# A change to a kernel

A Trainium2 kernel in raw Bass. Each change is traced through the code before it is run; then its result is given, and at the end why.

## The inputs

From the reference program:

~~~python
D_MODEL = 2048
BATCH = 1
SEQ = 256
DEPTH = 1
MLA_HEADS = 8
MLA_Q_RANK = 768
MLA_KV_RANK = 512
MLA_NOPE = 128
MLA_ROPE = 64
MLA_V = 128
ROPE_THETA = 10000.0
Q_BLOCK = 128
NSA_HEADS = 8
NSA_GROUPS = 2
NSA_HPG = NSA_HEADS // NSA_GROUPS
NSA_DK = 192
NSA_DV = 128
CMP_LEN = 32
CMP_STRIDE = 16
CMP_HIDDEN = 256
SLC_LEN = 64
SLC_TOPN = 16
WINDOW = 512
N_BRANCH = 3
NSA_Q_BLOCK = 64
REL_BUCKETS = 32
REL_MAX_DIST = 128
D_FF = 5632
EPS = 1e-6
MIX_WIDTH = MLA_HEADS * MLA_V + NSA_HEADS * NSA_DV
IN_SPLITS = (
    MLA_Q_RANK,
    MLA_KV_RANK,
    MLA_ROPE,
    NSA_HEADS * NSA_DK,
    N_BRANCH * NSA_GROUPS * NSA_DK,
    N_BRANCH * NSA_GROUPS * NSA_DV,
    NSA_HEADS * N_BRANCH,
)
D_IN = sum(IN_SPLITS)
kernel_name = 'hybrid_mla_nsa_macaron_adaln'
_drawn_inputs = setup_inputs
def setup_inputs(seed: int = 0) -> dict:
    key = jax.random.key(seed)
    keys = iter(jax.random.split(key, 40))
    L, D = DEPTH, D_MODEL
    def nrm(shape, s=1.0):
        return jax.random.normal(next(keys), shape, jnp.float32) * s
    def w(shape, fan_in, s=1.0):
        return nrm(shape, s * fan_in ** -0.5)
    def gain(shape):
        return 1.0 + nrm(shape, 0.02)
    return {
        'x': nrm((BATCH, SEQ, D)),
        'c': nrm((BATCH, D)),
        'w_ada': w((L, D, 9 * D), D, 0.5),
        'b_ada': nrm((L, 9 * D), 0.02),
        'norm_ffn1': gain((L, D)),
        'w1_gate': w((L, D, D_FF), D),
        'w1_up': w((L, D, D_FF), D),
        'w1_down': w((L, D_FF, D), D_FF),
        'norm_mix': gain((L, D)),
        'w_in': w((L, D, D_IN), D),
        'mla_q_norm': gain((L, MLA_Q_RANK)),
        'w_uq': w((L, MLA_Q_RANK, MLA_HEADS * (MLA_NOPE + MLA_ROPE)), MLA_Q_RANK),
        'mla_kv_norm': gain((L, MLA_KV_RANK)),
        'w_ukv': w((L, MLA_KV_RANK, MLA_HEADS * (MLA_NOPE + MLA_V)), MLA_KV_RANK),
        'pe_cmp_k': nrm((L, CMP_LEN, NSA_DK), 0.1),
        'w_cmp_k1': w((L, CMP_LEN * NSA_DK, CMP_HIDDEN), CMP_LEN * NSA_DK),
        'w_cmp_k2': w((L, CMP_HIDDEN, NSA_DK), CMP_HIDDEN),
        'pe_cmp_v': nrm((L, CMP_LEN, NSA_DV), 0.1),
        'w_cmp_v1': w((L, CMP_LEN * NSA_DV, CMP_HIDDEN), CMP_LEN * NSA_DV),
        'w_cmp_v2': w((L, CMP_HIDDEN, NSA_DV), CMP_HIDDEN),
        'rel_bias': nrm((REL_BUCKETS, NSA_HEADS), 0.1),
        'w_out': w((L, MIX_WIDTH, D), MIX_WIDTH),
        'norm_ffn2': gain((L, D)),
        'w2_gate': w((L, D, D_FF), D),
        'w2_up': w((L, D, D_FF), D),
        'w2_down': w((L, D_FF, D), D_FF),
        'norm_final': gain((D,)),
    }
def setup_inputs(seed=0):
    import zlib
    import numpy as np
    out = dict(_drawn_inputs(seed))
    spreads = {}
    factors = {'b_ada': 3.779,
     'norm_ffn1': 8.0,
     'norm_mix': 8.0,
     'mla_q_norm': 8.0,
     'mla_kv_norm': 8.0,
     'pe_cmp_k': 8.0,
     'w_cmp_k1': 3.644,
     'w_cmp_k2': 3.633,
     'pe_cmp_v': 40.092,
     'rel_bias': 24.502,
     'norm_ffn2': 23.001,
     'norm_final': 8.504}
    for name, (base, spread) in spreads.items():
        noise = np.random.default_rng([zlib.crc32(name.encode()), seed]).standard_normal(out[name].shape)
        drawn = base * np.exp(spread * noise) if base else spread * noise
        out[name] = __import__('jax').numpy.asarray(drawn.astype(out[name].dtype))
    for name, factor in factors.items():
        out[name] = (out[name] * factor).astype(out[name].dtype)
    return out
~~~

## The kernel

This version passes the check below. Parts that the changes do not touch are left out, as marked.

~~~python
from contextlib import ExitStack
import numpy as np
import concourse.bass as bass
from concourse import mybir
P = 128
F32 = mybir.dt.float32
F32R = mybir.dt.float32r
ALU = mybir.AluOpType
ACT = mybir.ActivationFunctionType
AX = mybir.AxisListType
D, SEQ, FF = 2048, 256, 5632
TT = SEQ // P
# ... lines 13 to 15 left out
Q_RANK, KV_RANK, ROPE, NOPE, VD = 768, 512, 64, 128, 128
HEADS = 8
DK = NOPE + ROPE
GROUPS, HPG = 2, 4
CMP_LEN, CMP_STRIDE, CMP_HID = 32, 16, 256
N_CMP = (SEQ - CMP_LEN) // CMP_STRIDE + 1
# ... lines 22 to 25 left out
CMP_IN_REACH = [min(N_CMP, ((t + 1) * P - CMP_LEN) // CMP_STRIDE + 1) for t in range(TT)]
C_Q, C_KV, C_KR = 0, Q_RANK, Q_RANK + KV_RANK
C_NQ = C_KR + ROPE
C_NK = C_NQ + HEADS * DK
C_NV = C_NK + 3 * GROUPS * DK
C_NG = C_NV + 3 * GROUPS * VD
# ... lines 32 to 38 left out
STAGES = {"gu0": (FF // CW, KD), "dn0": (D // CW, KF // 2), "win": (D_IN // CW + 1, KD // 2),
          "uq": (HEADS * DK // CW, Q_RANK // P // 2), "ukv": (HEADS * 2 * P // CW, KV_RANK // P // 2),
          "wout": (D // CW, KD // 2), "gu1": (FF // CW, KD), "dn1": (D // CW, KF // 2)}
def slot_of(stage, j, last):
    if stage in ("uq", "ukv"):
# ... lines 44 to 62 left out
def count_chunks():
# ... lines 64 to 68 left out
    for stage, u, accs in where:
        of[stage, u] = [(q + e, a) for e, a in enumerate(accs)]
        q += len(accs)
    assert q == ADA_CHUNKS
    before, steps, uses, last, step = {}, {}, [0, 0], [None, None], 0
# ... lines 74 to 133 left out
def rope_table():
    inv = np.float32(10000.0) ** (-np.arange(0, ROPE, 2, dtype=np.float32) / np.float32(ROPE))
    ang = np.arange(SEQ, dtype=np.float32)[:, None] * inv[None, :]
    both = np.stack([np.cos(ang), np.sin(ang)], 1).astype(np.float32)
    return np.ascontiguousarray(both.reshape(TT, P, 2, ROPE // 2).transpose(1, 0, 2, 3))
def decoder_layer(nc, x, c, w_ada, b_ada, norm_ffn1, w1_gate, w1_up, w1_down, norm_mix, w_in,
# ... lines 140 to 155 left out
    with ExitStack() as ctx:
        def sb(name, shape, dt=F32, within=ctx):
            return within.enter_context(nc.sbuf_tensor(name, shape, dt))
        def sem(name):
            return ctx.enter_context(nc.semaphore(name))
        ident = sb("ident", [P, P])
# ... lines 162 to 178 left out
        with ExitStack() as s:
            rope_tmp = sb("rope_tmp", [P, 4, HEADS // 2 * ROPE // 2], within=s)
# ... lines 181 to 192 left out
        with ExitStack() as s:
            cqT = [sb(f"cqT_{n}", [P, 6, SEQ], F32R, within=s) for n in ("hi", "lo")]
            with ExitStack() as s2:
                ckvT = [sb(f"ckvT_{n}", [P, 4, SEQ], F32R, within=s2) for n in ("hi", "lo")]
            with ExitStack() as s2:
                probsT = sb("probsT", [P, 2, 3 * P], within=s2)
            ckv_hold = sb("ckv_hold", [P, 2, 4 * SEQ], within=s)
            bias = sb("bias_toeplitz", [P, HEADS + 1, SEQ], within=s)
            krT = sb("krT", [P, SEQ], within=s)
            rope_sb = sb("rope_sb", [P, TT, 2, ROPE // 2], within=s)
            row_max = sb("row_max", [P, 24, 2], within=s)
            neg_max = sb("neg_max", [P, 24, 2], within=s)
            row_sum = sb("row_sum", [P, 24, 2], within=s)
        h_hold = sb("h_hold", [P, 2 * KD * SEQ])
        with ExitStack() as s:
            act_hi = sb("actT_hi", [P, KF, SEQ], F32R, within=s)
            act_lo = sb("actT_lo", [P, KF, SEQ], F32R, within=s)
        with ExitStack() as s:
            diag_r = sb("diag_rstd", [P, TT, P], within=s)
            bucket_sb = sb("bucket_sb", [BUCKETS + 1, 384], within=s)
            rel_sb = sb("rel_sb", [BUCKETS + 1, HEADS + 1], within=s)
            rev_sb = sb("rev_sb", [HEADS + 1, 384], within=s)
            v_rows = sb("v_rows", [NV, P], within=s)
        with ExitStack() as s:
            proj = sb("proj", [P, TT, D_IN], within=s)
            q_mla = sb("q_mla", [P, TT, HEADS * DK], within=s)
            kT128 = sb("kT128", [P, 6, SEQ], within=s)
            kT64 = sb("kT64", [P, 6, SEQ], within=s)
            v_cmp = sb("v_cmp", [P, GROUPS, HPG * VD], within=s)
# ... lines 222 to 233 stand in the diff
                w2k = sb("w2k", [P, 2, DK], within=s2)
            qkT = sb("qkT", [P, 2, 2 * SEQ], within=s)
            qrT = sb("qrT", [P, 2, SEQ], within=s)
        a_hold = sb("a_hold", [P, 2 * KF * SEQ])
        gates = sb("gates", [P, TT, HEADS * 3])
        coef = sb("coef", [P, 24, 2])
        cmp_stat = sb("cmp_stat", [P, 4, HEADS * TT])
        pe_sb = sb("pe_sb", [CMP_LEN, DK + VD])
        rstd_b = sb("rstd_b", [P, SEQ])
        x_sq = sb("x_sq", [P, TT, D // CW])
        cmp_p = norm_tmp
        o_nsa, o_mla = proj[:, :, 0:HEADS * VD], q_mla[:, :, 0:HEADS * VD]
        cmp_pT = kT128[:, 0:2, :]
        NSA = 2 * HEADS
        ps = ctx.enter_context(nc.psum_tensor("ps", [P, 8, CW], F32))
        T_BANK, ADA_BANK, MISC_BANK = 4, 6, 7
        raw_landed = [sem(f"raw_landed{s}") for s in range(RING)]
        hi_done, lo_done, mm_done = sem("hi_done"), sem("lo_done"), sem("mm_done")
        ada_landed = [sem(f"ada_landed{s}") for s in range(RING)]
        b_landed = [sem(f"b_landed{s}") for s in range(2)]
        acc_step = sem("acc_step")
        acc_turned, mod_done = sem("acc_turned"), sem("mod_done")
        const_landed, x_landed, rel_landed = sem("const_landed"), sem("x_landed"), sem("rel_landed")
        rel_set = sem("rel_set")
        ones_set, rows_set = sem("ones_set"), sem("rows_set")
        v_turned, v_done, silu_c_done = sem("v_turned"), sem("v_done"), sem("silu_c_done")
        rev_mm, rev_done, rev_stored = sem("rev_mm"), sem("rev_done"), sem("rev_stored")
        dve_step, pool_step = sem("dve_step"), sem("pool_step")
        gu = [{n: sem(f"{n}{f}") for n in ("silu_done", "prod_done", "prod_turned", "actT_hi_done",
                                          "actT_lo_done")} for f in range(2)]
        nrm = {n: {m: sem(f"{m}_{n}") for m in ("squares", "mean", "root", "xn_done", "turned", "tmp_done",
                                               "T_hi_done", "T_lo_done")}
               for n in ("ffn1", "mix", "ffn2", "mla", "o", "final")}
        gat = [{n: sem(f"{n}{f}") for n in ("diag_done", "gate_mm", "gate_b_done")} for f in range(3)]
        res = {n: {m: sem(f"{m}_{n}") for m in ("bank_read", "x_added")} for n in ("dn0", "wout", "dn1")}
        copied = {n: sem(f"copied_{n}") for n in ("win", "uq", "ukv")}
        A = {n: sem(n) for n in ("bias_landed", "kr_turned", "kr_copied",
                                 "q_turned", "qk_copied", "qr_copied", "scored", "maxed", "neg_done", "exped",
                                 "p_turned", "pT_copied", "pv_done", "o_done",
                                 "k_turned", "kT_copied", "kT64_copied", "v_turned_c", "pe_turned", "cmp_read",
                                 "kpe_done", "cw_used", "hid_done", "hid_turned", "hidT_copied",
# ... lines 275 to 281 stand in the diff
        NBANKS = {"ffn1": 1, "mix": 3, "ffn2": 2, "mla": 2, "o": 3}
        ROW_BANK = (MISC_BANK, T_BANK + 1)
        FINAL_PIECES = [(t, c) for t in range(TT) for c in range(D // CW)]
        KEY_BANK = (T_BANK, 2, T_BANK)
        SHIFT_OF = {"ffn1": 0, "mix": 3, "ffn2": 6}
        RSTD_USE = {"ffn1": 1, "mix": 2, "ffn2": 3}
        rstd_mm, rstd_b_done, shifted = sem("rstd_mm"), sem("rstd_b_done"), sem("shifted")
        def shift_col(n, k):
            c = SHIFT_OF[n] * KD + k
            return mod_cols[:, c:c + 1]
        ada_by_pe = sem("ada_by_pe")
        def ada_use(q, p):
            return 2 * q + p // RING + 1 + (CMP_PANELS // RING if q >= LATE else 0)
        tile_done = sem("tile_done")
        TILE_BASE, n_units = {}, 0
        for stage in ("dn0", "win", "wout", "dn1"):
            TILE_BASE[stage] = n_units
            n_units += STAGES[stage][0]
        def wait_products(eng, U, t):
            if t == 0 and U.stage in TILE_BASE:
                eng.wait_ge(tile_done, U.at(lambda u: TILE_BASE[U.stage] + u + 1))
            else:
                eng.wait_ge(mm_done, U.done(STAGES[U.stage][1] - 1))
        def ada_steps(U, e, n):
            return U.at(lambda u: ADA_STEPS[ADA_OF[U.stage, u][e][0]] + n)
        block = ctx.enter_context(nc.Block())
        @block.sync
        def _(sp):
# ... lines 310 to 377 left out
            small = [(Unit(stage, u), j, w) for stage, w in (("uq", w_uq_t), ("ukv", w_ukv_t))
# ... lines 379 to 383 left out
            for m in range(CMP_PANELS):
                l0 = m % 8 * 4
# ... lines 386 to 389 left out
                rows, src = [(P, k1[0:P]), (ROPE, k1[P:DK]), (P, v1)][m // 8]
                sp.dma_start(ada_raw[0:rows, m % RING, :].rearrange("p (l n) -> p l n", l=4),
                             src[:, l0:l0 + 4, :]).then_inc(ada_landed[m % RING], 16)
                if m == RING:
                    sp.wait_ge(mm_done, Unit("win", STAGES["win"][0] - 1).done(KD // 2 - 1))
                    sp.dma_start(rope_sb[:, :, :, :], rope_c).then_inc(A["rope_landed"], 16)
# ... lines 396 to 399 left out
            for i, (U, j, w) in enumerate(small[RING:]):
# ... lines 401 to 423 left out
            for i, (t, c) in enumerate(FINAL_PIECES):
                sp.wait_ge(final_done, i + 1)
                sl = slice(c * CW, (c + 1) * CW)
                sp.dma_start(out_t[:, t, sl], x_sb[:, t, sl]).then_inc(stored, 16)
            sp.wait_ge(stored, 16 * TT * (D // CW))
        @block.gpsimd
        def _(pool):
            pool.memset(b_row[:, :, :], 0.0).then_inc(rows_set, 1)
            pool.memset(ones[:, :], 1.0).then_inc(ones_set, 1)
            n_step = 0
            def rotate(t1, t2, cos, sin, tmp):
                nonlocal n_step
                for o, a, b in ((0, t1, cos), (1, t2, sin), (2, t1, sin), (3, t2, cos)):
                    pool.tensor_tensor(tmp[o], a, b, ALU.mult).then_inc(pool_step, 1)
                n_step += 4
                pool.wait_ge(pool_step, n_step)
                pool.tensor_tensor(t1, tmp[0], tmp[1], ALU.subtract).then_inc(pool_step, 1)
                pool.tensor_tensor(t2, tmp[2], tmp[3], ALU.add).then_inc(pool_step, 1)
                n_step += 2
                pool.wait_ge(pool_step, n_step)
            def round_lo(n, r, T, k):
                pool.wait_ge(nrm[n]["T_hi_done"], r + 1)
                pool.tensor_tensor(T[1][:, k:k + 2, :].rearrange("p k n -> p (k n)"), norm_tmp[:, r % 2, :],
                                   T[0][:, k:k + 2, :].rearrange("p k n -> p (k n)").bitcast(F32), ALU.subtract)\
                    .then_inc(nrm[n]["T_lo_done"], 1)
            for r in range(KD // 2):
                round_lo("ffn1", r, (hT_hi, hT_lo), 2 * r)
# ... lines 451 to 456 stand in the diff
            for r in range(5):
                round_lo("mla", r, cqT if r < 3 else ckvT, 2 * r if r < 3 else 2 * r - 6)
            half, hh = ROPE // 2, HEADS // 2
            pool.wait_ge(A["rope_landed"], 16)
            pool.wait_ge(mod_done, LATE)
            for t in range(TT):
                kr = proj[:, t, C_KR:C_KR + ROPE]
                rotate(kr[:, 0:half], kr[:, half:ROPE], rope_sb[:, t, 0, :], rope_sb[:, t, 1, :],
                       [rope_tmp[:, o, 0:half] for o in range(4)])
            pool.wait_ge(copied["uq"], 2 * STAGES["uq"][0])
            for t in range(TT):
                for h0 in (0, hh):
                    qr = q_mla[:, t, h0 * DK:(h0 + hh) * DK].rearrange("p (h d) -> p h d", h=hh)
                    cos, sin = (rope_sb[:, t, o, :].unsqueeze(1).broadcast_to([P, hh, half]) for o in range(2))
                    rotate(qr[:, :, NOPE:NOPE + half], qr[:, :, NOPE + half:DK], cos, sin,
                           [rope_tmp[:, o, :].rearrange("p (h d) -> p h d", h=hh) for o in range(4)])
        @block.tensor
        def _(pe):
            def three(bank, lhs_hi, lhs_lo, rhs_hi, rhs_lo, start, stop):
                pe.matmul(bank, lhs_hi, rhs_hi, start=start, stop=False)
                pe.matmul(bank, lhs_hi, rhs_lo, start=False, stop=False)
                return pe.matmul(bank, lhs_lo, rhs_hi, start=False, stop=stop)
            def panel(U, j, T, k, bank, first, last, width=CW, tile_ready=None):
                signal_tile = last and U.stage in TILE_BASE
                pe.wait_ge(lo_done, U.done(j))
                s = U.slot(j)
                for t in range(TT):
                    if tile_ready is not None:
                        tile_ready(t)
                    for kk in range(2):
                        mm = three(ps[:, bank + t, 0:width], T[0][:, k + kk, t * P:(t + 1) * P],
# ... lines 488 to 490 left out
                    if t == 0 and signal_tile:
                        mm.then_inc(tile_done, 1)
                mm.then_inc(mm_done, 1)
            def turn_ada(U, e):
# ... lines 495 to 499 left out
                for b in range(4):
                    mm = pe.transpose(ps[:, ADA_BANK, b * P:(b + 1) * P], acc[:, a, b * P:(b + 1) * P], ident[:, :])
                mm.then_inc(acc_turned, 1)
            def start_ada(q, after):
                for p in (1, 3, 5, 7):
                    pe.wait_ge(ada_landed[p % RING], q * 32 + 16 * (p // RING + 1))
                    for kk in range(2):
                        k = 2 * p + kk
                        mm = pe.matmul(ps[0:1, ROW_BANK[q % 2], :], silu_c[:, k:k + 1],
                                       ada_raw[:, p % RING, kk * CW:(kk + 1) * CW], start=k == 2, stop=k == KD - 1)
                    mm.then_inc(ada_by_pe, 1)
                    if p in after:
                        after[p]()
            def turn_norm(n, r, src):
# ... lines 514 to 520 left out
                for kk in range(2):
                    for t in range(TT):
                        dst = ps[:, T_BANK + r % nb, (kk * TT + t) * P:(kk * TT + t + 1) * P]
                        mm = pe.transpose(dst, src(2 * r + kk, t), ident[:, :])
                mm.then_inc(nrm[n]["turned"], 1)
            def x_tile(k, t):
                return x_sb[:, t, k * P:(k + 1) * P]
            def spread_rstd(n, bank):
                pe.wait_ge(nrm[n]["xn_done"], 1)
                for t in range(TT):
                    mm = pe.matmul(ps[:, bank, t * P:(t + 1) * P], ones[:, :], diag_r[:, t, :], start=True, stop=True)
                mm.then_inc(rstd_mm, 1)
# ... lines 533 to 536 left out
            def turn_products(f, U):
                pe.wait_ge(gu[f]["prod_done"], U.at(lambda u: 2 * u + 2))
                for b in range(2):
                    for kk in range(2):
                        for t in range(TT):
                            mm = pe.transpose(ps[:, T_BANK + b, (kk * TT + t) * P:(kk * TT + t + 1) * P],
                                              act_sg[:, t, (2 * b + kk) * P:(2 * b + kk + 1) * P], ident[:, :])
                    mm.then_inc(gu[f]["prod_turned"], 1)
# ... lines 545 to 587 left out
            pe.transpose(ps[:, MISC_BANK, 0:NV], v_rows[:, :], ident[0:NV, 0:NV]).then_inc(v_turned, 1)
# ... lines 589 to 647 left out
            def turn_keys(r):
                for i in range(2):
                    for t in range(TT):
                        k0 = C_NK + (2 * r + i) * DK
                        cols = slice(i * SEQ + t * P, i * SEQ + (t + 1) * P)
                        pe.transpose(ps[:, KEY_BANK[r], cols], proj[:, t, k0:k0 + P], ident[:, :])
                        mm = pe.transpose(ps[0:ROPE, KEY_BANK[r] + 1, cols], proj[:, t, k0 + P:k0 + DK], ident[:, :])
                mm.then_inc(A["k_turned"], 1)
            id32 = ident[0:CMP_LEN, 0:CMP_LEN]
            pe.transpose(ps[:, MISC_BANK, 0:32], pe_sb[:, 0:P], id32)
            pe.transpose(ps[0:ROPE, MISC_BANK, 32:64], pe_sb[:, P:DK], id32)
            pe.transpose(ps[:, MISC_BANK, 64:96], pe_sb[:, DK:DK + VD], id32).then_inc(A["pe_turned"], 1)
            pe.wait_ge(copied["win"], 2 * ((C_NV - 1) // CW + 1))
            pe.wait_ge(nrm["mix"]["tmp_done"], KD // 2)
            turn_keys(0)
            turn_keys(1)
            project_in(Unit("win", STAGES["win"][0] - 1), LAST_W)
            pe.wait_ge(A["kT_copied"], 2)
            pe.wait_ge(A["kT64_copied"], 2)
            turn_keys(2)
            pe.wait_ge(copied["win"], 2 * ((C_NV + GROUPS * VD - 1) // CW + 1))
            for g in range(GROUPS):
                for t in range(TT):
                    mm = pe.transpose(ps[:, 2, g * SEQ + t * P:g * SEQ + (t + 1) * P],
# ... lines 672 to 677 stand in the diff
                    pe.wait_ge(A["kpe_done"], (4, 8, 12)[which])
# ... lines 679 to 687 stand in the diff
                    if r == 0:
                        pe.wait_ge(A["kT_copied"], 3)
                        pe.wait_ge(A["kT64_copied"], 3)
                        pe.wait_ge(nrm["mla"]["xn_done"], 4)
                    c0 = C_Q if r < 3 else C_KV - 6 * P
                    turn_norm("mla", r, lambda k, t: proj[:, t, c0 + k * P:c0 + (k + 1) * P])
            n = GROUPS * N_CMP
# ... lines 695 to 703 stand in the diff
                pe.wait_ge(A["cmp_w_landed"], 32)
                for rows, c0 in ((P, 0), (ROPE, P)):
                    for i in range(2):
                        mm = pe.matmul(ps[0:rows, 5, c0 // 4:c0 // 4 + n], w2k[:, i, c0:c0 + rows], hidT[:, i, :],
                                       start=i == 0, stop=i == 1)
                mm.then_inc(A["kc_mm"], 1)
            def compressed_values():
                for g in range(GROUPS):
                    for h in range(HPG):
                        for i in range(2):
                            mm = pe.matmul(ps[32 * h:32 * h + N_CMP, 6 + g, h * VD:(h + 1) * VD],
                                           hidT[:, 2 + i, g * N_CMP:(g + 1) * N_CMP], w2v[:, i, :],
                                           start=i == 0, stop=i == 1)
                mm.then_inc(A["kc_mm"], 1)
            between_units = {("uq", 0): turn_hidden, ("uq", 1): compressed_keys, ("uq", 2): compressed_values}
            for stage, T, n0 in (("uq", cqT, 0), ("ukv", ckvT, 3)):
                for u in range(STAGES[stage][0]):
                    L = STAGES[stage][1]
                    b = 2 * ((u + (stage == "ukv")) % 2)
                    def tile_ready(t):
                        if u >= 2:
                            pe.wait_ge(copied[stage], 2 * (u - 2) + t + 1)
                        elif stage == "ukv":
                            pe.wait_ge(copied["uq"], 2 * (u + 1) + t + 1)
# ... lines 728 to 739 left out
            pe.wait_ge(A["hidT_copied"], 1)
            for t in range(TT):
                mm = pe.transpose(ps[:, T_BANK, t * P:(t + 1) * P], proj[:, t, C_KR - ROPE:C_KR + ROPE], ident[:, :])
            mm.then_inc(A["kr_turned"], 1)
            pe.wait_ge(A["kc_copied"], 2)
            pe.wait_ge(A["vc_copied"], 2 * HPG)
            pe.wait_ge(A["pads_set"], 3)
            def turn_q(u):
# ... lines 748 to 761 left out
                for t in range(TT):
                    cols = slice(t * P, (t + 1) * P)
                    cols2 = slice(SEQ + t * P, SEQ + (t + 1) * P)
                    if nsa:
                        q0 = C_NQ + h * DK
                        pe.transpose(ps[:, T_BANK, cols], proj[:, t, q0:q0 + NOPE], ident[:, :])
                        mm = pe.transpose(ps[:, T_BANK, cols2], proj[:, t, q0 + NOPE:q0 + NOPE + P], ident[:, :])
                    else:
                        pe.transpose(ps[:, T_BANK, cols], q_mla[:, t, h * DK:h * DK + NOPE], ident[:, :])
                        pe.transpose(ps[:, T_BANK, cols2], kv_mla[:, t, h * 2 * P:h * 2 * P + P], ident[:, :])
                        mm = pe.transpose(ps[:, T_BANK + 1, cols], q_mla[:, t, (h + 1) * DK - P:(h + 1) * DK], ident[:, :])
                mm.then_inc(A["q_turned"], 1)
            def score(u):
# ... lines 775 to 783 left out
                else:
                    pe.wait_ge(copied["ukv"], 2 * STAGES["ukv"][0])
                kx = (1 + u % 2) * GROUPS + h // HPG
                for t in range(TT):
# ... lines 788 to 792 left out
                    mm = pe.matmul(dst, q_rope, kT64[:, kx, 0:w] if nsa else krT[:, 0:w], start=False, stop=True)
                mm.then_inc(A["scored"], 1)
                if nsa and u % 2 == 0:
                    g = h // HPG
                    for t in range(TT):
                        dst = ps[:, 5, t * SEQ + h * 32:t * SEQ + h * 32 + N_CMP]
                        pe.matmul(dst, qkT[:, b, t * P:(t + 1) * P], kc128[:, g * N_CMP:(g + 1) * N_CMP],
                                  start=True, stop=False)
                        mm = pe.matmul(dst, qkT[:, b, SEQ + t * P:SEQ + (t + 1) * P],
                                       kc64[:, g * N_CMP:(g + 1) * N_CMP], start=False, stop=True)
                    mm.then_inc(A["cmp_scored"], 1)
            def turn_p(u):
# ... lines 805 to 809 left out
                for b in range(3):
                    mm = pe.transpose(ps[:, 6 + u % 2, b * P:(b + 1) * P], probs[:, u % 2, b * P:(b + 1) * P],
                                      ident[:, :])
                mm.then_inc(A["p_turned"], 1)
            def times_v(u):
# ... lines 815 to 817 left out
                for t in range(TT):
                    for kt in range(t + 1):
                        if u >= NSA:
                            v = kv_mla[:, kt, (u - NSA) * 2 * P + P:(u - NSA + 1) * 2 * P]
                        else:
                            kx = (1 + u % 2) * GROUPS + u // 2 // HPG
                            v = proj[:, kt, C_NV + kx * VD:C_NV + (kx + 1) * VD]
                        mm = pe.matmul(ps[:, u % 2, t * P:(t + 1) * P], probsT[:, u % 2, (t + kt) * P:(t + kt + 1) * P],
                                       v, start=kt == 0, stop=kt == t)
                mm.then_inc(A["pv_done"], 1)
            def turn_cmp():
                pe.wait_ge(A["qk_copied"], 2 * HEADS)
                pe.wait_ge(A["qr_copied"], HEADS)
                for t in range(TT):
                    pe.wait_ge(A["cmp_exped"], t + 1)
                    for g in range(GROUPS):
                        mm = pe.transpose(ps[:, T_BANK + t, g * P:(g + 1) * P], cmp_p[:, t, g * P:(g + 1) * P],
                                          ident[:, :])
                    mm.then_inc(A["cmp_turned"], 1)
            def cmp_times_v(t):
# ... lines 838 to 842 left out
                for g in range(GROUPS):
# ... lines 844 to 894 left out
        def _(act):
            def hi(U, j):
# ... lines 897 to 901 left out
                act.activation(part(U, w_hi, s), part(U, raw, s), ACT.Copy).then_inc(hi_done, 1)
            def silu(f, U):
                act.wait_ge(mm_done, U.done(KD - 2))
                for t in range(TT):
                    act.activation(act_sg[:, t, :], ps[:, t, :], ACT.Silu).then_inc(gu[f]["silu_done"], 1)
            def actT(f, U):
                for b in range(2):
                    act.wait_ge(gu[f]["prod_turned"], U.at(lambda u: 2 * u + b + 1))
                    at = U.at(lambda u: (4 * u + 2 * b) * SEQ)
                    act.activation(act_hi[:, :, :].rearrange("p k n -> p (k n)")[:, bass.ds(at, CW)],
                                   ps[:, T_BANK + b, :], ACT.Copy).then_inc(gu[f]["actT_hi_done"], 1)
# ... lines 913 to 925 left out
            def round_hi(n, r, T, k):
# ... lines 927 to 942 left out
                else:
                    ins = act.activation(T[:, k:k + 2, :].rearrange("p k n -> p (k n)"), src, ACT.Copy)
                ins.then_inc(nrm[n]["T_hi_done"], 1)
            def copy_rstd(n, bank):
                act.wait_ge(rstd_mm, RSTD_USE[n])
                act.activation(rstd_b[:, :], ps[:, bank, 0:SEQ], ACT.Copy).then_inc(rstd_b_done, 1)
            def gate_copy(f, c, dst, factor):
                act.wait_ge(gat[f]["gate_mm"], c + 1)
                act.activation(dst[:, c * CW:(c + 1) * CW], ps[:, MISC_BANK, :], ACT.Copy, scale=factor)\
                   .then_inc(gat[f]["gate_b_done"], 1)
            def copy_out(stage, U, dst, bank, width=CW):
                at = U.at(lambda u: u * CW)
                for t in range(TT):
                    wait_products(act, U, t)
                    act.activation(dst[:, t, bass.ds(at, width)], ps[:, bank + t, 0:width], ACT.Copy)\
                       .then_inc(copied[stage], 1)
            dma = act.dma_start
            dma(ident[:, :], ident_c).then_inc(const_landed, 16)
# ... lines 961 to 972 left out
            act.activation(silu_c[:, :], v_cols[:, VROWS["c"]:NV], ACT.Silu).then_inc(silu_c_done, 1)
# ... lines 974 to 1033 left out
                        copy_out("win", before(U), proj, 0)
            fresh_unit("mix", Unit("win", 0), 1, res["dn0"]["x_added"], Unit("dn0", D // CW - 1))
            for U in units(act, "win", 1, STAGES["win"][0] - 1, 2):
                project_in(U)
            last_in = Unit("win", STAGES["win"][0] - 1)
            project_in(last_in)
            def copy_keys(r):
                act.wait_ge(A["k_turned"], r + 1)
                act.activation(kT128[:, 2 * r:2 * r + 2, :].rearrange("p k n -> p (k n)"), ps[:, KEY_BANK[r], :],
                               ACT.Copy).then_inc(A["kT_copied"], 1)
            copy_keys(0)
            copy_keys(1)
            for i, (c0, w) in enumerate(((C_Q, Q_RANK), (C_KV, KV_RANK))):
                for t in range(TT):
                    act.activation(q_mla[:, t, c0:c0 + w], proj[:, t, c0:c0 + w], ACT.Square,
                                   accum_out=stat[:, 0, 2 * i + t:2 * i + t + 1]).then_inc(nrm["mla"]["squares"], 1)
            for j in range(STAGES["uq"][1]):
                hi(Unit("uq", 0), j)
            copy_out("win", last_in, proj, 0, LAST_W)
            copy_keys(2)
            act.wait_ge(copied["win"], 2 * STAGES["win"][0])
            act.activation(gates[:, :, :], proj[:, :, C_NG:D_IN], ACT.Exp, scale=-1.0).then_inc(A["gates_exp"], 1)
            load_root_table()
            root("mla", 4)
            for r in range(5):
# ... lines 1059 to 1065 stand in the diff
                stage, u = small_units[i]
                copy_out(stage, Unit(stage, u), q_mla if stage == "uq" else kv_mla, 2 * (i % 2))
            for i, (stage, u) in enumerate(small_units):
# ... lines 1069 to 1074 stand in the diff
            act.activation(krT[ROPE:P, :], ps[ROPE:P, T_BANK, 0:SEQ], ACT.Copy).then_inc(A["kr_copied"], 1)
            def copy_q(u):
                nsa = u < NSA
                if nsa and u % 2:
                    return
                e = u // 2 if nsa else u - HEADS
                act.wait_ge(A["q_turned"], e + 1)
                if e >= 2:
                    act.wait_ge(A["scored"], 2 * e - 2 if e < HEADS + 2 else e + HEADS - 1)
                act.activation(qkT[:, e % 2, :], ps[:, T_BANK, :], ACT.Copy).then_inc(A["qk_copied"], 1)
            def exps(u):
                act.wait_ge(A["neg_done"], u + 1)
                for t in range(TT):
                    sl = slice(t * P, t * P + (t + 1) * P)
                    act.activation(probs[:, u % 2, sl], probs[:, u % 2, sl], ACT.Exp, bias=neg_max[:, u, t:t + 1],
                                   scale=SCALE, accum_out=row_sum[:, u, t:t + 1]).then_inc(A["exped"], 1)
            def copy_p(u):
                act.wait_ge(A["p_turned"], u + 1)
                if u >= 2:
                    act.wait_ge(A["pv_done"], u - 1)
                act.activation(probsT[:, u % 2, :], ps[:, 6 + u % 2, 0:3 * P], ACT.Copy).then_inc(A["pT_copied"], 1)
            last = NSA + HEADS
            for s in range(last + 3):
                if s < last:
# ... lines 1099 to 1106 left out
                if s == last:
                    for t in range(TT):
                        act.wait_ge(A["cmp_turned"], t + 1)
                        act.activation(cmp_pT[:, t, :], ps[:, T_BANK + t, 0:SEQ], ACT.Copy).then_inc(A["cmp_copied"], 1)
# ... lines 1111 to 1136 left out
        def _(dve):
# ... lines 1138 to 1148 left out
            def add_ada(U, e, p):
# ... lines 1150 to 1153 left out
                for kk in range(2):
# ... lines 1155 to 1162 left out
                    dve.scalar_tensor_tensor(acc[:, a, :], ada_raw[:, slot, kk * CW:(kk + 1) * CW], silu_c[:, k:k + 1],
                                             b_row[:, a, :] if k == 0 else acc[:, a, :], ALU.mult, ALU.add)\
                       .then_inc(acc_step, 1)
            def start_chunk(q, after):
# ... lines 1167 to 1173 left out
                dve.tensor_tensor(acc[0:1, q % 2, :], acc[0:1, q % 2, :], ps[0:1, ROW_BANK[q % 2], :], ALU.add)\
                   .then_inc(acc_step, 1)
            def sum_ada(U, e):
# ... lines 1177 to 1179 left out
                dve.tensor_reduce(mod_cols[:, bass.ds(col * 4, 4)],
                                  ps[:, ADA_BANK, :].rearrange("p (b n) -> p b n", b=4), AX.X, ALU.add)\
                   .then_inc(mod_done, 1)
            def rstd(n, parts):
                w = parts[-1][1]
                for i, (a, b, size) in enumerate(parts):
                    ins = dve.tensor_scalar(stat[:, 1, a:b], stat[:, 0, a:b], 1.0 / size, EPS, ALU.mult, ALU.add)
# ... lines 1187 to 1192 left out
                then_wait(dve.tensor_scalar(e, e, -0.5, 1.5, ALU.mult, ALU.add))
                then_wait(dve.tensor_tensor(out_, r, e, ALU.mult))
            def x_rstd(n):
                dve.wait_ge(nrm[n]["squares"], 2 * (D // CW))
                then_wait(dve.tensor_reduce(stat[:, 0, 0:TT], x_sq[:, :, :], AX.X, ALU.add))
                rstd(n, [(0, TT, D)])
            def norm_x(n):
                x_rstd(n)
                for t in range(TT):
                    ins = dve.tensor_scalar(diag_r[:, t, :], ident[:, :], stat[:, 5, t:t + 1], None, ALU.mult)
                ins.then_inc(nrm[n]["xn_done"], 1)
            def make_scale(n, seg, mods):
                dve.wait_ge(mod_done, mods)
                g0 = VROWS[n]
                then_wait(dve.scalar_tensor_tensor(scale_cols[:, :], mod_cols[:, seg * KD:(seg + 1) * KD], 1.0,
                                                   v_cols[:, g0:g0 + KD], ALU.add, ALU.mult))
# ... lines 1209 to 1223 left out
            def round_lo(n, r):
                dve.wait_ge(nrm[n]["T_hi_done"], r + 1)
                for kk in range(2):
                    k = 2 * r + kk
                    ins = dve.scalar_tensor_tensor(hT_lo[:, k, :], norm_tmp[:, r % 2, kk * SEQ:(kk + 1) * SEQ],
                                                   shift_col(n, k), hT_hi[:, k, :].bitcast(F32), ALU.add, ALU.subtract)
# ... lines 1230 to 1250 left out
            def residual(U, gate):
                s = res[U.stage]
                at = U.at(lambda u: u * CW)
                for t in range(TT):
# ... lines 1255 to 1259 left out
                    dve.tensor_tensor(xs, xs, act_sg[:, t, :], ALU.add).then_inc(s["x_added"], 1)
                dve.wait_ge(s["x_added"], U.at(lambda u: 2 * u + 2))
            def gate_diag(f, c, seg):
                if c >= 2:
                    dve.wait_ge(gat[f]["gate_mm"], c - 1)
                for b in range(4):
                    col = seg * KD + 4 * c + b
                    ins = dve.tensor_scalar(norm_tmp[:, c % 2, b * P:(b + 1) * P], ident[:, :],
# ... lines 1268 to 1277 left out
            def first_features(i):
# ... lines 1279 to 1281 left out
                then_wait(dve.scalar_tensor_tensor(scale_cols[:, cols], mod_cols[:, KD + 4 * i:KD + 4 * i + 4], 1.0,
                                                   v_cols[:, g0 + 4 * i:g0 + 4 * i + 4], ALU.add, ALU.mult))
# ... lines 1284 to 1356 left out
                gate_up_unit(0, U)
            down_unit(0, Unit("dn0", 0))
            for U in units(dve, "dn0", 1, D // CW):
                down_unit(0, U)
            fresh_unit(Unit("win", 0), "mix", 4, 20, 1,
                       lambda: residual(Unit("dn0", D // CW - 1), gate_b))
            for U in units(dve, "win", 1, STAGES["win"][0] - 1, 2):
                for j in range(8):
                    lo(U, j)
                    ada_between(U, j)
                    if j == 3 and U.first % 2 == 0:
                        sum_ada(before(U), 0)
            U = Unit("win", STAGES["win"][0] - 1)
            for j in range(8):
                lo(U, j)
            def copy_rope_keys(r):
                dve.wait_ge(A["k_turned"], r + 1)
                dve.tensor_copy(kT64[0:ROPE, 2 * r:2 * r + 2, :].rearrange("p k n -> p (k n)"), ps[0:ROPE, KEY_BANK[r] + 1, :])\
                   .then_inc(A["kT64_copied"], 1)
            def add_position(i, rows, dst, src):
                for g in range(GROUPS):
                    for a in range(2):
                        ls = slice(16 * a, 16 * a + 16)
                        blocks = src(g)[:, 16 * a:16 * a + 16 * N_CMP].rearrange("p (n b) -> p b n", b=16)
# ... lines 1381 to 1386 stand in the diff
            for i, rows in enumerate((P, ROPE, P)):
                ins = dve.tensor_copy(peT[0:rows, i, :], ps[0:rows, MISC_BANK, 32 * i:32 * i + 32])
            then_wait(ins)
            dve.wait_ge(A["kT_copied"], 1)
            add_position(0, P, kpe128, lambda g: kT128[:, g, :])
            dve.wait_ge(A["kT64_copied"], 1)
            add_position(1, ROPE, kpe64, lambda g: kT64[0:ROPE, g, :])
            copy_rope_keys(2)
            dve.wait_ge(A["v_turned_c"], 1)
            add_position(2, P, vpe, lambda g: ps[:, 2, g * SEQ:(g + 1) * SEQ])
            dve.wait_ge(nrm["mla"]["squares"], 4)
            rstd("mla", [(0, TT, Q_RANK), (TT, 2 * TT, KV_RANK)])
            for i, (c0, w) in enumerate(((C_Q, Q_RANK), (C_KV, KV_RANK))):
                for t in range(TT):
                    at = proj[:, t, c0:c0 + w]
                    dve.tensor_scalar(at, at, stat[:, 5, 2 * i + t:2 * i + t + 1], None, ALU.mult)\
                       .then_inc(nrm["mla"]["xn_done"], 1)
            for j in range(STAGES["uq"][1]):
                lo(Unit("uq", 0), j)
            then_wait(dve.memset(v_cmp[:, :, :], 0.0))
            dve.wait_ge(A["gates_exp"], 1)
            then_wait(dve.tensor_scalar(gates[:, :, :], gates[:, :, :], 1.0, None, ALU.add))
            then_wait(dve.reciprocal(gates[:, :, :], gates[:, :, :]))
# ... lines 1410 to 1419 stand in the diff
                dve.tensor_copy(kc64[0:ROPE, :], ps[0:ROPE, 5, 32:32 + n]).then_inc(A["kc_copied"], 1)
            def copy_values():
                dve.wait_ge(A["kc_mm"], 2)
                for g in range(GROUPS):
# ... lines 1424 to 1430 stand in the diff
                lo(Unit(stage, u), j)
                if j == STAGES[stage][1] - 1 and (stage, u) in after_unit:
                    after_unit[stage, u]()
                if 0 <= i - 2 < 8:
                    add_ada(Unit("late", 0), 0, i - 2)
            sum_ada(Unit("late", 0), 0)
            def copy_qr(u):
                if u >= NSA:
                    e = u - HEADS
                    dve.wait_ge(A["q_turned"], e + 1)
                    dve.wait_ge(A["scored"], 2 * e - 2 if e < HEADS + 2 else e + HEADS - 1)
                    dve.tensor_copy(qrT[:, e % 2, :], ps[:, T_BANK + 1, 0:SEQ]).then_inc(A["qr_copied"], 1)
            def maxima(u):
                dve.wait_ge(A["scored"], u + 1)
                if u == 0:
                    dve.wait_ge(A["bias_landed"], 16)
                if u >= 2:
                    dve.wait_ge(A["p_turned"], u - 1)
                h = u // 2 if u < NSA else HEADS
                for t in range(TT):
                    sl = slice(t * P, t * P + (t + 1) * P)
                    dve.tensor_tensor_reduce(probs[:, u % 2, sl], ps[:, 2 + u % 2, sl], bias[:, h, (1 - t) * P:SEQ],
                                             1.0, -3e38, ALU.add, ALU.max, row_max[:, u, t:t + 1])\
                       .then_inc(A["maxed"], 1)
                dve.wait_ge(A["maxed"], 2 * u + 2)
                dve.tensor_scalar(neg_max[:, u, :], row_max[:, u, :], -SCALE, None, ALU.mult).then_inc(A["neg_done"], 1)
            def outputs(u):
# ... lines 1458 to 1465 left out
                for t in range(TT):
                    dst, src = o[:, t, h * VD:(h + 1) * VD], ps[:, u % 2, t * P:(t + 1) * P]
                    if nsa and u % 2:
                        dve.wait_ge(A["o_done"], 2 * u)
                        ins = dve.scalar_tensor_tensor(dst, src, coef[:, u, t:t + 1], dst, ALU.mult, ALU.add)
# ... lines 1471 to 1475 left out
            def cmp_logits():
                then_wait(dve.memset(cmp_p[:, :, 0:SEQ], 0.0))
                dve.wait_ge(A["cmp_scored"], HEADS)
                for t in range(TT):
                    first = (1 - t) * P + CMP_LEN - 1
                    reach = CMP_STRIDE * (CMP_IN_REACH[t] - 1) + 1
                    dve.tensor_tensor(cmp_view(t, cmp_p[:, t, 0:SEQ]), cmp_view(t, ps[:, 5, t * SEQ:(t + 1) * SEQ]),
                                      bias[:, 0:HEADS, first:first + reach:CMP_STRIDE], ALU.add)\
                       .then_inc(A["cmp_read"], 1)
            def cmp_shift(t):
                pc, m = cmp_view(t, cmp_p[:, t, 0:SEQ]), cmp_stat[:, t, 0:HEADS]
                dve.wait_ge(A["cmp_read"], t + 1)
                then_wait(dve.tensor_reduce(m, pc, AX.X, ALU.max))
# ... lines 1489 to 1491 left out
            def cmp_coef(t):
                s = cmp_stat[:, 2 + t, 0:HEADS]
                dve.wait_ge(A["cmp_exped"], t + 1)
                then_wait(dve.tensor_reduce(s, cmp_view(t, cmp_p[:, t, 0:SEQ]), AX.X, ALU.add))
# ... lines 1496 to 1498 left out
            def cmp_outputs(t):
                for h in range(HEADS):
# ... lines 1501 to 1503 left out
                    dve.scalar_tensor_tensor(dst, ps[:, 2 + h // HPG, h % HPG * VD:(h % HPG + 1) * VD],
                                             cmp_stat[:, 2 + t, h:h + 1], dst, ALU.mult, ALU.add)\
# ... lines 1506 to 1566 left out
def kernel(**inputs):
# ... lines 1568 to 1577 left out
    for i, (shape, dtype) in enumerate(_OUTS):
# ... lines 1579 to 1584 left out
~~~

## The check

Each version is built for the chip and then run in the instruction-level simulator with its race detector on. The run must end, and the outputs must be finite and agree with the reference within bounds. A version can fail by a data race, a semaphore race, a deadlock, NaN or inf, wrong values, a read of memory that it has not written, or a refusal by the build. The simulator fills memory that was never written with NaN and refuses most reads of bytes that still belong to an earlier tile.

## Change 1, to the kernel above

~~~diff
--- before.py
+++ after.py
@@ -222,12 +222,13 @@
             kc128 = sb("kc128", [P, GROUPS * N_CMP], within=s)
             kc64 = sb("kc64", [P, GROUPS * N_CMP], within=s)
             with ExitStack() as s2:
-                kpe128 = sb("kpe128", [P, CMP_LEN, GROUPS * N_CMP], within=s2)
-                kpe64 = sb("kpe64", [ROPE, CMP_LEN, GROUPS * N_CMP], within=s2)
-                vpe = sb("vpe", [P, CMP_LEN, GROUPS * N_CMP], within=s2)
+                kpe128 = sb("kpe128", [P, CMP_LEN, 32], within=s2)
+                kpe64 = sb("kpe64", [ROPE, CMP_LEN, 32], within=s2)
+                vpe = sb("vpe", [P, CMP_LEN, 32], within=s2)
             kv_mla = sb("kv_mla", [P, TT, HEADS * 2 * P], within=s)
             with ExitStack() as s2:
-                hid = sb("hid", [GROUPS * N_CMP, 2, CMP_HID], within=s2)
+                hid = sb("hid", [P, 2, CMP_HID], within=s2)
+                pick = sb("pick", [P, 32], within=s2)
                 hidT = sb("hidT", [P, 4, GROUPS * N_CMP], within=s2)
                 w2v = sb("w2v", [P, 2, VD], within=s2)
                 peT = sb("peT", [P, 3, CMP_LEN], within=s2)
@@ -275,7 +276,7 @@
                                  "kc_mm", "kc_copied", "vc_copied", "gates_exp",
                                  "gates_done", "cmp_scored", "cmp_ready", "cmp_exped",
                                  "cmp_turned", "cmp_copied", "cmp_pv", "cmp_o", "cmp_w_landed",
-                                 "rope_landed", "pads_set")}
+                                 "rope_landed", "pads_set", "cmp_pads_set", "pick_set")}
         final_done, final_b_landed, stored = sem("final_done"), sem("final_b_landed"), sem("stored")
         NORM_OF = {"gu0": "ffn1", "win": "mix", "gu1": "ffn2", "wout": "o"}
         ada_after = {"gu0": 4, "dn0": 4, "win": 0, "gu1": 4}
@@ -451,6 +452,10 @@
             pool.wait_ge(mm_done, Unit("dn0", D // CW - 1).done(KF // 2 - 1))
             pool.memset(kT64[ROPE:P], 0.0).then_inc(A["pads_set"], 1)
             pool.memset(kc64[ROPE:P], 0.0).then_inc(A["pads_set"], 1)
+            pool.wait_ge(A["pads_set"], 2)
+            for i, blocks in enumerate((kpe128, vpe, kpe64)):
+                pool.memset(blocks[:, :, GROUPS * N_CMP:32], 0.0).then_inc(A["cmp_pads_set"], 1)
+                pool.wait_ge(A["cmp_pads_set"], i + 1)
             pool.wait_ge(mm_done, Unit("win", STAGES["win"][0] - 1).done(KD // 2 - 1))
             pool.memset(krT[0:ROPE], 0.0).then_inc(A["pads_set"], 1)
             pool.wait_ge(A["pads_set"], 3)
@@ -672,6 +677,7 @@
                                       proj[:, t, C_NV + g * VD:C_NV + (g + 1) * VD], ident[:, :])
             mm.then_inc(A["v_turned_c"], 1)
             pe.wait_ge(mod_done, LATE)
+            pe.wait_ge(A["cmp_pads_set"], 3)
             for m in range(CMP_PANELS):
                 which, l0 = m // 8, m % 8 * 4
                 if m % 8 == 0:
@@ -679,9 +685,9 @@
                 pe.wait_ge(ada_landed[m % RING], 16 * (2 * LATE + m // RING + 1))
                 blocks, rows = ((kpe128, P), (kpe64, ROPE), (vpe, P))[which]
                 for l in range(4):
-                    mm = pe.matmul(ps[0:GROUPS * N_CMP, 6 + which // 2, 0:CMP_HID], blocks[:, l0 + l, :],
+                    mm = pe.matmul(ps[32 * l:32 * l + 32, 6 + which // 2, 0:CMP_HID], blocks[:, l0 + l, :],
                                    ada_raw[0:rows, m % RING, l * CMP_HID:(l + 1) * CMP_HID],
-                                   start=m in (0, 16) and l == 0, stop=m in (15, 23) and l == 3)
+                                   start=m in (0, 16), stop=m in (15, 23))
                 mm.then_inc(A["cw_used"], 1)
                 if m % 3 == 2 and m >= 8 and m < 23:
                     r = (m - 8) // 3
@@ -695,9 +701,10 @@
             def turn_hidden():
                 pe.wait_ge(nrm["mla"]["tmp_done"], 5)
                 pe.wait_ge(A["hid_done"], 2)
+                pe.wait_ge(A["pick_set"], 1)
                 for i in range(4):
-                    mm = pe.transpose(ps[:, 4, i * 32:i * 32 + n], hid[:, i // 2, i % 2 * P:(i % 2 + 1) * P],
-                                      ident[0:n, 0:n])
+                    mm = pe.matmul(ps[:, 4, i * 32:(i + 1) * 32], hid[:, i // 2, i % 2 * P:(i % 2 + 1) * P],
+                                   pick[:, :], start=True, stop=True)
                 mm.then_inc(A["hid_turned"], 1)
             def compressed_keys():
                 pe.wait_ge(A["hidT_copied"], 1)
@@ -1059,7 +1066,7 @@
                 round_hi("mla", r, cqT[0] if r < 3 else ckvT[0], 2 * r if r < 3 else 2 * r - 6)
             for i in range(2):
                 act.wait_ge(A["cw_used"], (16, 24)[i])
-                act.activation(hid[:, i, :], ps[0:GROUPS * N_CMP, 6 + i, 0:CMP_HID], ACT.Silu)\
+                act.activation(hid[:, i, :], ps[:, 6 + i, 0:CMP_HID], ACT.Copy)\
                    .then_inc(A["hid_done"], 1)
             small_units = [("uq", u) for u in range(STAGES["uq"][0])] + [("ukv", u) for u in range(STAGES["ukv"][0])]
             def copy_small(i):
@@ -1069,6 +1076,10 @@
                 if i > 0:
                     for j in range(STAGES[stage][1]):
                         hi(Unit(stage, u), j)
+                    if i == 1:
+                        act.wait_ge(A["hid_turned"], 1)
+                        act.activation(hidT[:, :, :], ps[:, 4, 0:P].rearrange("p (i n) -> p i n", n=32)
+                                       [:, :, 0:GROUPS * N_CMP], ACT.Silu).then_inc(A["hidT_copied"], 1)
                     copy_small(i - 1)
             copy_small(len(small_units) - 1)
             act.wait_ge(A["kr_turned"], 1)
@@ -1381,6 +1392,8 @@
                         dve.tensor_tensor(dst[:, ls, g * N_CMP:(g + 1) * N_CMP], blocks,
                                           peT[0:rows, i, ls].unsqueeze(2).broadcast_to([rows, 16, N_CMP]), ALU.add)\
                            .then_inc(A["kpe_done"], 1)
+            dve.tensor_reduce(pick[:, :], ident[:, :].rearrange("p (l n) -> p n l", n=32), AX.X, ALU.add)\
+               .then_inc(A["pick_set"], 1)
             copy_rope_keys(0)
             copy_rope_keys(1)
             dve.wait_ge(A["pe_turned"], 1)
@@ -1410,10 +1423,6 @@
             for r in range(5):
                 round_tmp("mla", r)
             n = GROUPS * N_CMP
-            def copy_hidden():
-                dve.wait_ge(A["hid_turned"], 1)
-                dve.tensor_copy(hidT[:, :, :], ps[:, 4, 0:P].rearrange("p (i n) -> p i n", n=32)[:, :, 0:n])\
-                   .then_inc(A["hidT_copied"], 1)
             def copy_keys():
                 dve.wait_ge(A["kc_mm"], 1)
                 dve.tensor_copy(kc128[:, :], ps[:, 5, 0:n]).then_inc(A["kc_copied"], 1)
@@ -1424,7 +1433,7 @@
                     for h in range(HPG):
                         rows, cols = slice(32 * h, 32 * h + N_CMP), slice(h * VD, (h + 1) * VD)
                         dve.tensor_copy(v_cmp[rows, g, cols], ps[rows, 6 + g, cols]).then_inc(A["vc_copied"], 1)
-            after_unit = {("uq", 1): copy_hidden, ("uq", 2): copy_keys, ("ukv", 0): copy_values}
+            after_unit = {("uq", 2): copy_keys, ("ukv", 0): copy_values}
             small = [(stage, u, j) for stage in ("uq", "ukv") for u in range(STAGES[stage][0])
                      for j in range(STAGES[stage][1])]
             for i, (stage, u, j) in enumerate(small[STAGES["uq"][1]:]):
~~~

### Trace

1. Hunks in order.
 - Allocation: `kpe128`, `kpe64`, `vpe` go from 30 to 32 columns; `hid` goes from 30 to 128 rows; `pick` [P, 32] is new.
 - Semaphores: `cmp_pads_set` and `pick_set` are added.
 - gpsimd: three memsets of columns 30:32.
 - PE panel loop: waits `cmp_pads_set` 3; the matmul output becomes `ps[32*l:32*l+32, 6 or 7, 0:256]`; start is set for every l.
 - `turn_hidden`: four transposes become four matmuls with `pick` into bank 4.
 - ACT: the `hid` copy uses Copy over 128 rows; Silu moves to a new read of bank 4 into `hidT` at i == 1.
 - DVE: builds `pick` from `ident`; `copy_hidden` and its table entry are removed.

2. Space. N_CMP = (256-32)//16+1 = 15, so 30 columns become 32. Each kpe buffer is 32*32*4 = 4096 B; three make 12288 B, inside the 16384 B of `kv_mla`, which is allocated once s2 closes. From the start of `proj`: 38592 + 12288 + 6144 + 6144 + 4096 + 120 + 120 = 67504; `kv_mla` ends at 83888. Then `hid` 2048, `pick` 128, `hidT` 480, `w2v` 1024, `peT` 384, `w2k` 1536 end at 89488. `qkT` and `qrT` end at 90032, as before. `a_hold` is 90112. Alignment padding of a few dozen bytes does not cross it, so nothing after it moves.

3. Do the aliases of the moved buffers clash? Offsets 67504 to 89488 lie in `act_lo` (45056 to 90112), read last by dn0 matmuls. The Pool memsets follow `pool.wait_ge(mm_done, Unit("dn0", D // CW - 1).done(KF // 2 - 1))`. `pick` is written by DVE after `fresh_unit`, whose argument is the last dn0 `residual`, and after the win `lo` calls. The body that holds residual's wait is left out, but it must read the dn0 products before `x_added`. `qkT` slot 0 covers `hid` exactly, and slot 1 covers `pick`, `hidT`, `w2v`, `peT` and 32 B of `w2k`. `copy_q` waits `q_turned`, raised by PE after `turn_hidden`, `compressed_keys` and `compressed_values`; the Trainium skill's tensor engine page says matmuls complete in program order. The DMA waits for `w2v` and `w2k` are in left-out lines; those buffers move by 128 B within the same dead region.

4. Pads. Pool waits `pads_set` 2, which only its own two memsets raise, then makes three increments with waits 1, 2, 3. The third `pads_set` increment comes later, so wait 2 has one meaning. Could DVE's `add_position` race with the memsets? Its columns are g*15:(g+1)*15, that is 0:15 and 15:30, and the pads are 30:32: no byte is shared. PE waits both `kpe_done` and `cmp_pads_set` 3 before reading. ACT's later ukv copies over the same bytes follow `cw_used` 24, behind that PE wait.

5. The panel matmuls. m=0: l=0..3 write partitions 0, 32, 64, 96 of bank 6, each with start. Does the start at l=1 erase l=0's bits? The PSUM page of the Trainium skill has the zero region as bank × the quadrants written; an M=32 output at 32l touches only quadrant l. Thus m=1 accumulates in all four. m=8 uses `kpe64`, K=64, start False, the same quadrants. m=15 stops; m=16 starts bank 7, and m=23 stops. Each quadrant holds the sum over its own l residue. Interleaved `turn_norm` uses banks 4 and 5 and leaves these bits alone.

6. Operand legality. Output starts 0/32/64/96 are column tiles; `compressed_values` already writes at 32*h. The lhsT slice is [rows, 32] contiguous from partition 0. K of 128 and 64 both start at row 0, so no differing row-tile starts meet in the bank.

7. The output now covers partitions 32 to 127 of banks 6 and 7; are older readers there finished? `sum_ada` reads all of bank 6, closed by `pe.wait_ge(mod_done, LATE)`. Bank 7's position transposes are read into `peT` before any `kpe_done`, and m=16 waits 12. Those whole-instruction waits cover every partition.

8. `hid`. ACT waits `cw_used` 16, copies bank 6, then 24 and bank 7. All 128 rows were written: rows 30 and 31 of each quadrant are products of the zero pads, finite zeros. While ACT reads bank 6, PE is in other banks. PE overwrites 6 and 7 in `compressed_values`, after `hid_done` 2.

9. `pick`: the view "p (l n) -> p n l", n=32, reduced over l, gives pick[p, n] = 1 where p % 32 == n. The matmul has lhsT `hid` [128, 128 columns] and rhs `pick` [128, 32], so out[c, n] = sum over l of hid[32l+n, c]: the whole hidden sum, before Silu, as needed. Previously Silu acted on the full sum; it still does. Both operands are F32. Four starts in bank 4 clear bits, but each group is a single start-and-stop matmul, so data of earlier columns stays. PE waits `pick_set` 1, and `tmp_done` 5 clears bank 4's old readers.

10. The moved `hidT` write. ACT reads `ps[:, 4, 0:P]` as 4 blocks of 32, takes 0:30, into [P, 4, 30]: shapes agree. `hidT_copied` gets one increment, as before. Readers `compressed_keys` and the `kr` transposes into T_BANK wait it. `compressed_values` follows on PE.

11. Can ACT's `hid_turned` wait deadlock? At i=1 ACT has issued `hi` for uq 1, then waits. `turn_hidden` needs uq 0 at most; its `hi` and `lo` precede, and `tile_ready` asks nothing of ACT for u < 2. `tmp_done` 5 comes from DVE's `round_tmp`, before the small loop. `hid_done` 2 precedes on ACT. The dispatch of `between_units` is left out, but its keys place `turn_hidden` at uq 0, and PE has no need of `copy_small(0)` until uq 2. The chain ends.

12. Removed `copy_hidden` took the DVE wait on `hid_turned`. `copy_keys` still waits `kc_mm` 1, which follows `hidT_copied`, itself behind `hid_turned`. `n` stays defined for `copy_keys`. No DVE access loses its order.

13. Weighing: no fault follows from the printed lines. The riskiest access is four open accumulation groups in one bank, closed by the 32-row quadrant outputs with start on each quadrant's first matmul; next is the pad read, closed by `pe.wait_ge(A["cmp_pads_set"], 3)`. The forecast is a pass; the residual risk lies in unprinted waits.

Verdict before the run: it passes the check (chance of passing: 87 in 100).

### Result

The version passed the check. It also gave the right result on a Trainium2 chip.

## Why change 1 passed

A near version failed with a data race:

~~~text
RaceCondition: Serialization hazard (Pool instruction with Q7 core 0 writing SBUF partitions 64-79 then Pool instruction with Q7 core 4 writing SBUF partitions 64-79): the earlier instruction is Pool instruction #17 and engine Pool is only synchronized with Pool instructions through #15 when the current instruction issues; two Q7 cores both reading, or both writing, the same 16 SBUF partitions at the same time can corrupt data and hang the Pool engine (seen on trn2 hardware). Make the Pool engine wait for the earlier instruction's completion before it issues the current one.
Earlier instruction:
[cut]
~~~

From that version to this one:

~~~diff
--- before.py
+++ after.py
@@ -453,10 +453,11 @@
             pool.memset(kT64[ROPE:P], 0.0).then_inc(A["pads_set"], 1)
             pool.memset(kc64[ROPE:P], 0.0).then_inc(A["pads_set"], 1)
-            for blocks in (kpe128, kpe64, vpe):
+            pool.wait_ge(A["pads_set"], 2)
+            for i, blocks in enumerate((kpe128, vpe, kpe64)):
                 pool.memset(blocks[:, :, GROUPS * N_CMP:32], 0.0).then_inc(A["cmp_pads_set"], 1)
+                pool.wait_ge(A["cmp_pads_set"], i + 1)
             pool.wait_ge(mm_done, Unit("win", STAGES["win"][0] - 1).done(KD // 2 - 1))
             pool.memset(krT[0:ROPE], 0.0).then_inc(A["pads_set"], 1)
             pool.wait_ge(A["pads_set"], 3)
-            pool.wait_ge(A["cmp_pads_set"], 3)
             for r in range(5):
                 round_lo("mla", r, cqT if r < 3 else ckvT, 2 * r if r < 3 else 2 * r - 6)
~~~

The change could most easily have broken at the new Pool memsets. `kT64[ROPE:P]` and `kc64[ROPE:P]` start at partition 64, so Q7 core 0 writes 64-79. `kpe128[:, :, GROUPS * N_CMP:32]` starts at 0, so core 4 writes 64-79.

The skill's GPSIMD page says consecutive Pool instructions are no barrier between cores. The message supplies the deciding rule: two cores both writing the same 16 partitions at the same time can corrupt data and hang the engine. It names partitions, not bytes.

`pool.wait_ge(A["pads_set"], 2)` closes this, since both memsets have then completed. The near version lacked it and ran `kpe128` first. Its message reports core 0, then core 4, on 64-79, which fits only a start-64 write followed by a start-0 write of more than 64 rows. The pair is cut from the message; likely it is `kc64` (or `kT64`), then `kpe128`.

In the earlier kernel `krT[0:ROPE]` followed the pads; it touches partitions 0-63 only, and `pool.wait_ge(A["pads_set"], 3)` preceded the full-height `round_lo`.

The three new memsets all start at 0 and so map to equal cores; the message does not show the new order or the waits after each memset needed, and each alone is not run. The last of them does keep the place of the removed wait before `round_lo`.

The trace in hindsight. Step 5 settled the largest change: each start clears only its own quadrant. Step 4 quoted the wait that decides the near case, but treated it as a question of semaphore meaning; its "no byte is shared" tested only DVE against Pool. It never asked which Q7 core writes which partitions, so the reason for that wait was missed, and step 13 ranked other accesses as riskiest.

The byte sums 67504, 83888, 89488 and 90032 recount correctly.

Step 3 leaned on unseen waits in `residual` and for the `w2v` and `w2k` DMAs; step 11 leaned on the unseen dispatch of `between_units`. The pass settles those for the simulator, and the chip run gave the right result.

To carry over. When a change adds Pool memsets next to others, map each operand's Q7 cores from its own start partition; where two instructions put different cores on the same 16 partitions, look for a completion wait between them, even if no byte is shared.
